# A change to a kernel

A Trainium2 kernel in Tile. Each change is traced through the code before it is run; then its result is given, and at the end why.

## The inputs

From the reference program:

~~~python
D_MODEL = 1024
BATCH = 1
SEQ = 1024
DEPTH = 1
DEC_BATCH = 8
DEC_SEQ = 8
PAST_LEN = 2048
PAGE_SIZE = 128
N_MEM = 256
MLA_HEADS = 8
QK_NOPE = 64
QK_ROPE = 32
V_HEAD = 64
Q_LORA = 256
KV_LORA = 128
MLA_W = MLA_HEADS * V_HEAD
MLA_SCALE = (QK_NOPE + QK_ROPE) ** -0.5
ROPE_BASE = 10000.0
RWKV_HEADS = 4
RWKV_N = 64
RWKV_W = RWKV_HEADS * RWKV_N
DECAY_LORA = 64
AAA_LORA = 64
SHIFT_COLS = 3 * RWKV_W + DECAY_LORA + AAA_LORA
GN_EPS = 64e-5
X_HEADS = 4
X_HEAD_DIM = 64
X_W = X_HEADS * X_HEAD_DIM
X_SCALE = X_HEAD_DIM ** -0.5
MIX_W = MLA_W + RWKV_W + X_W
IN_SPLITS = (Q_LORA, KV_LORA, QK_ROPE, MLA_W, SHIFT_COLS, RWKV_W, X_W, X_W)
IN_COLS = Q_LORA + KV_LORA + QK_ROPE + MLA_W + SHIFT_COLS + RWKV_W + X_W + X_W
Q_BLOCK = 128
RMS_EPS = 1e-6
NEG_INF = -1e30
kernel_name = 'hymba_mla_rwkv7_memory_decoder_step'
~~~

## The kernel

This version passes the check below. Parts that the changes do not touch are left out, as marked.

~~~python
from contextlib import ExitStack, nullcontext
import numpy as np
import concourse.bass as bass
import concourse.tile as tile
from concourse import mybir
from concourse.bass import ds
F32 = mybir.dt.float32
F32R = mybir.dt.float32r
BF16 = mybir.dt.bfloat16
I32 = mybir.dt.int32
AF = mybir.ActivationFunctionType
ALU = mybir.AluOpType
AX = mybir.AxisListType
PSUM = bass.MemoryType.PSUM
P = 128
D = 1024
SEQ = 1024
NS = 64
NT = SEQ + NS
DB, DT = 8, 8
KT = D // P
N_MEM = 256
PAST = 2048
PAGES = 16
RMS_EPS = 1e-6
GN_EPS = 64e-5
MLA_SCALE = 96.0 ** -0.5
NEG = -1e30
AH, NH, YA = 0, 1, 0
BEW = 3
MS, MT, MO, MP = 2, 1, 1, 3
AHEAD, QO = 0, range(8)
MMB = 2
SPS, SPT, PGB = 1, 1, 4
MB = (1, 2)
NHA = (0, 1, 3, 4, 6)
XB, NRB, SQB, ACP = 8, 4, 3, (5, 6, 7)
XS, OP = 2, 5
KVP, RWA = 3, 1
RB = dict(rwa=RWA, rwb=1, rwc=1, rwd=1)
CH = [(0, 384), (384, 768), (768, 1088)]
WCUT, NPB = 4, 1
NF, NE, NG = 39, 6, 45
FB, EWB, ZMB = 1, 2, 3
HS = 2
SEGS = (0, 1, 2, 3, 4, 5, 6, 7, None)
STB = 1
NNP = 1
FT, FP, FK, FB0 = 3, 2, 2, 4
SQD = 7
BCP, RPA = 0, 0
WPOOL = ()
E05 = float(np.exp(-0.5))
O_CQ, O_CKV, O_KR, O_GM, O_Z, O_GR, O_QX, O_GX = 0, 256, 384, 416, 928, 1824, 2080, 2336
def consts():
# ... lines 56 to 58 left out
    half = 16
    inv = 1.0 / (10000.0 ** (np.arange(half, dtype=f) * f(2.0 / 32)))
    pos = np.concatenate([np.arange(SEQ), PAST + np.tile(np.arange(DT), DB)]).astype(f)
# ... lines 62 to 86 left out
    cm = np.zeros((P, 2, 64), f)
# ... lines 88 to 119 left out
def layouts(a):
    A = {k: np.asarray(v) for k, v in a.items()}
# ... lines 122 to 126 left out
    def mt(c0, n):
        return w[:, c0:c0 + n * P].reshape(KT, P, n, P).transpose(2, 1, 0, 3)
# ... lines 129 to 165 left out
OUTS = [
# ... lines 167 to 171 left out
class K:
    pass
def mm3(nc, out, lh, ll, rh, rl, start, stop):
    nc.tensor.matmul(out, lhsT=lh, rhs=rh, start=start, stop=False)
    nc.tensor.matmul(out, lhsT=lh, rhs=rl, start=False, stop=False)
    nc.tensor.matmul(out, lhsT=ll, rhs=rh, start=False, stop=stop)
def build(tc, A, dbg=None, upto=99):
    nc = tc.nc
    g = K()
    with ExitStack() as ctx:
        per = ctx.enter_context(tc.tile_pool(name="per", bufs=1))
        g.ident = per.tile([P, P], F32, name="ident")
        g.gate_d = tc.dram_tile([8, P, NT], F32, name="gate_d")
        g.mix_d = tc.dram_tile([8, P, NT], F32, name="mix_d")
        g.qx_d = tc.dram_tile([2, P, NT], F32, name="qx_d")
        g.zm_d = tc.dram_tile([7, P, NT], F32, name="zm_d")
        g.kr_d = tc.dram_tile([5, P, 2, 4, P], F32, name="kr_d")
        g.kn_d = tc.dram_tile([5, P, 2, 4, P], F32, name="kn_d")
        g.bv_d = tc.dram_tile([5, P, 2, 256], F32, name="bv_d")
        g.mix_s = per.tile([P, 4, NS], F32, name="mix_s")
        g.cqs = per.tile([P, 2, NS], F32, name="cqs")
        g.cks = per.tile([P, NS], F32, name="cks")
        g.ckn = per.tile([NS, P], F32, name="ckn")
        g.kps = per.tile([32, NS], F32, name="kps")
        g.dC = per.tile([P, 2, 24], F32, name="dC")
        rsb, rps = phase_a(tc, A, g)
        phase_b(tc, A, g, rsb, rps)
def phase_a(tc, A, g):
    nc = tc.nc
    ident = g.ident
    with ExitStack() as ctx:
        sp = ctx.enter_context(tc.tile_pool(name="p1", bufs=1))
        pm = ctx.enter_context(tc.tile_pool(name="p1ps", bufs=1, space=PSUM))
        mm = lambda: pm.tile([P, 512], F32, name="mm", tag="mm", bufs=MMB)
        def right(name, n=3):
            q = tc.alloc_tile_pool(name=name, bufs=1, side="right")
            v = tc.alloc_tile_pool(name=name + "ps", bufs=1, side="right", space=PSUM)
            return q, v, lambda tag="ax", banks=n: v.tile([P, 512], F32, name=tag, tag=tag, bufs=banks)
        def drop(q, v):
            v.release()
            q.release()
        lng = sp.tile([P, KT], F32, name="lng")
        nc.sync.dma_start(out=lng, in_=A["lng"])
        xh = sp.tile([P, KT, NT], F32R, name="xh")
        xl = sp.tile([P, KT, NT], F32R, name="xl")
        ss = sp.tile([P, 9], F32, name="ss")
        inv = sp.tile([P, 9], F32, name="inv")
        rep = sp.tile([P, NT], F32, name="rep")
        nc.vector.memset(ss, 1.0)
        mu = sp.tile([P, 7], F32, name="mu")
        omu = sp.tile([P, 7], F32, name="omu")
        ssh = sp.tile([P, 7, 8], F32, name="ssh")
        shc = sp.tile([P, 7, 9], F32, name="shc")
        mpow = sp.tile([P, 1], F32, name="mpow")
        nc.vector.memset(mpow, -0.5)
        wp = tc.alloc_tile_pool(name="p1w", bufs=1)
# ... lines 228 to 230 left out
        def wtile(i, tag, dt):
            if 2 <= i < FT:
                return np_.tile([P, KT, P], dt, name="w" + tag, tag=f"{tag}{i}", bufs=1)
            return wp.tile([P, KT, P], dt, name="w" + tag, tag=tag, bufs=2)
        def wload(i, cut=1):
            t = wtile(i, "wr", F32)
            src = A[order[i][2]][order[i][3]]
            n = KT // cut
            for c in range(cut):
                nc.sync.dma_start(out=t[:, c * n:(c + 1) * n], in_=src[:, c * n:(c + 1) * n])
            wr[i] = t
        def rsqrt(out, ssum, n, cols):
            nc.gpsimd.tensor_scalar(out=out, in0=ssum, scalar1=1.0 / n, scalar2=RMS_EPS, op0=ALU.mult, op1=ALU.add)
            nc.gpsimd.tensor_tensor(out=out, in0=out, in1=mpow.broadcast_to([P, cols]), op=ALU.pow)
# ... lines 245 to 262 left out
        def chunks(i):
# ... lines 264 to 269 left out
            if kind == "z":
                zt = zp.tile([P, 1 + SEQ + 72], F32, name="zt", tag="zt", bufs=2)
# ... lines 272 to 274 left out
            for (a, b) in CH:
# ... lines 276 to 287 left out
                elif kind == "qx":
                    g2 = wp.tile([P, 384], F32, name="g2", tag="g2", bufs=2)
                    nc.vector.tensor_tensor(out=g2[:, :b - a], in0=ps[:, :b - a], in1=rep[:, a:b], op=ALU.mult)
                    nc.sync.dma_start(out=g.qx_d[j, :, a:b], in_=g2[:, :b - a])
                else:
                    g2 = wp.tile([P, 384], F32, name="g2", tag="g2", bufs=2)
                    nc.vector.tensor_tensor(out=g2[:, :b - a], in0=ps[:, :b - a], in1=rep[:, a:b], op=ALU.mult)
                    th = wp.tile([P, 384], F32, name="th", tag="th", bufs=2)
# ... lines 296 to 302 left out
            if kind == "z":
                nc.gpsimd.tensor_copy(out=shc[:, j, 0:1], in_=zt[:, SEQ:SEQ + 1])
                nc.gpsimd.tensor_copy(out=shc[:, j, 1:9], in_=zs[:, :, 8])
                zm = zp.tile([P, NT + 8], F32, name="zm", tag="zm", bufs=2)
# ... lines 307 to 312 left out
        def all_chunks():
            first = [chunks(i) for i in range(FT)]
            for i in range(3):
                if i == 0:
                    for j in range(FP * (KT // FK - 1)):
                        next(first[j % FP])
                for f in first:
                    next(f, None)
                    yield
            for i in range(FT, len(order)):
                yield from chunks(i)
                yield
        todo = all_chunks()
        done = [0]
        def fill(upto):
            while done[0] < upto:
                next(todo)
                done[0] += 1
        zp = tc.alloc_tile_pool(name="zp", bufs=1, side="right")
        np_, nps, pt = right("st", STB)
        fbank = lambda: nps.tile([P, 512], F32, name="fm", tag="fm", bufs=FB0)
        ones = np_.tile([P, 1], F32, name="ones")
        nc.vector.memset(ones, 1.0)
        for ci, (a, b) in enumerate(CH):
            t0 = 3 * ci
            ac = {}
            BCE = nc.gpsimd if BCP else nc.vector
            xvs = []
            def square(k):
                xv = xvs[k]
                eng = nc.gpsimd if k in ACP else nc.vector
                if eng not in ac:
                    ac[eng] = np_.tile([P, 384], F32, name="ac", tag=f"ac{len(ac)}", bufs=2)
                    nc.scalar.activation(out=ac[eng][:, :b - a], in_=xv, func=AF.Square)
                else:
                    sq = np_.tile([P, 384], F32, name="sq", tag="sq", bufs=SQB)
                    nc.scalar.activation(out=sq[:, :b - a], in_=xv, func=AF.Square)
                    eng.tensor_tensor(out=ac[eng][:, :b - a], in0=ac[eng][:, :b - a], in1=sq[:, :b - a], op=ALU.add)
            for k in range(KT):
                xs = np_.tile([P, 384], F32, name="xs", tag="xs", bufs=XB)
# ... lines 353 to 379 left out
            bc = np_.tile([P, 3, P], F32, name="bc", tag="bc", bufs=1)
# ... lines 381 to 389 left out
        mk = tc.alloc_tile_pool(name="mk", bufs=1)
        g.mkv = mk.tile([P, 2, 256], F32, name="mkv")
        g.bdh = mk.tile([P, 2, 512], F32R, name="bdh")
        g.bdl = mk.tile([P, 2, 512], F32R, name="bdl")
        kq = tc.alloc_tile_pool(name="kvt", bufs=1)
        kv = tc.alloc_tile_pool(name="kvtps", bufs=1, space=PSUM)
        with tc.issue_after(g.last):
            mem_kv(tc, A, g, kq, lambda: kv.tile([P, 512], F32, name="pk", tag="pk", bufs=2),
                   lambda: kv.tile([P, 512], F32, name="ax", tag="ax", bufs=1))
        drop(kq, kv)
        fill(NE)
        mq = tc.alloc_tile_pool(name="mem", bufs=1)
        mv = tc.alloc_tile_pool(name="memps", bufs=1, space=PSUM)
        bank = lambda: mv.tile([P, 512], F32, name="xS", tag="xS", bufs=XS)
        obank = lambda: mv.tile([P, 512], F32, name="xO", tag="xO", bufs=1)
# ... lines 405 to 411 left out
        sh = q.tile([9, 7 * P], F32, name="sh")
# ... lines 413 to 424 left out
        g.lat = tc.alloc_tile_pool(name="lat", bufs=1, side="right")
        g.lath = g.lat.tile([P, 3, SEQ], F32R, name="lath", tag="lath")
        g.latl = g.lat.tile([P, 3, SEQ], F32R, name="latl", tag="latl")
        g.krT = g.lat.tile([P, SEQ], F32, name="krT", tag="krT")
# ... lines 429 to 436 left out
        raq = tc.alloc_tile_pool(name="nraw", bufs=1, side="right")
        slot = lambda dt: raq.tile([P, O_GM], dt, name="nr", tag="nr", bufs=KT)
        raw = []
# ... lines 440 to 444 left out
        with tc.tile_pool(name="nat", bufs=1) as nq, tc.tile_pool(name="natps", bufs=1, space=PSUM) as nv:
            nw = nat_weights(nc, A, nq, raw, slot)
            natural(tc, A, g, nq, mm, lambda: nv.tile([P, 512], F32, name="ax", tag="ax", bufs=NPB), xh, xl, inv, rsqrt, nw)
        raq.release()
    return rq, rv
def nat_weights(nc, A, sp, raw, slot):
    W = O_GM
    w = K()
    w.h = sp.tile([P, KT, W], F32R, name="nh")
    w.l = []
    raw.append(sp.tile([P, W], F32, name="nr7", tag="nr7"))
# ... lines 456 to 464 left out
def natural(tc, A, g, sp, mm, pt, xh, xl, inv, rsqrt, nw):
    nc = tc.nc
    ident = g.ident
    W = O_GM
    nh, nl = nw.h, nw.l
    kvg = sp.tile([P, P], F32, name="kvg")
    nc.sync.dma_start(out=kvg, in_=A["kvg"])
    qng = sp.tile([P, 2], F32, name="qng")
    nc.sync.dma_start(out=qng, in_=A["qng"])
    rk = sp.tile([P, 9, 64], F32, name="rk")
    nc.sync.dma_start(out=rk, in_=A["ropek"])
    for t in range(9):
        n = P if t < 8 else NS
        c = slice(t * P, t * P + n)
        ps = mm()
        for k in range(KT):
            mm3(nc, ps[:n, :W], xh[:, k, c], xl[:, k, c], nh[:, k], nl[k], k == 0, k == KT - 1)
        nt = sp.tile([P, W], F32, name="nt", tag="nt", bufs=2)
        nc.scalar.activation(out=nt[:n], in_=ps[:n, :W], func=AF.Copy, scale=inv[:n, t:t + 1])
        jk = sp.tile([P, 256], F32, name="jk", tag="jk", bufs=1)
        s2 = sp.tile([P, 2], F32, name="s2", tag="s2", bufs=3)
# ... lines 486 to 491 left out
        cn = sp.tile([P, 256 + 128 + 128], F32, name="cn", tag="cn", bufs=2)
# ... lines 493 to 496 left out
        t1 = sp.tile([P, 32], F32, name="t1", tag="t1", bufs=2)
        nc.gpsimd.tensor_tensor(out=t1[:n, 0:16], in0=nt[:n, 400:416], in1=rk[:n, t, 32:48], op=ALU.mult)
        nc.gpsimd.tensor_tensor(out=t1[:n, 16:32], in0=nt[:n, 384:400], in1=rk[:n, t, 48:64], op=ALU.mult)
        t2 = sp.tile([P, 32], F32, name="t2", tag="t2", bufs=2)
# ... lines 501 to 507 left out
        if t < 8:
            nc.sync.dma_start(out=A["ckv_p"][0, 0, c], in_=cn[:, 256:384])
            nc.sync.dma_start(out=A["kpe_p"][0, 0, c], in_=cn[:, 384:416])
            lt = sp.tile([P, 4, P], F32, name="lt", tag="lt", bufs=2)
# ... lines 512 to 526 left out
def rwkv_vectors(tc, A, sp):
    nc = tc.nc
    r = K()
    hv = sp.tile([P, 7, 2], F32, name="hv")
    nc.sync.dma_start(out=hv, in_=A["hv"])
    r.wa = sp.tile([P, 256], F32, name="wa")
    nc.sync.dma_start(out=r.wa, in_=A["wa"])
    r.scan = sp.tile([P, 512], BF16, name="rscan")
    nc.vector.memset(r.scan, 1.0)
    nc.vector.memset(r.scan.rearrange("p (a b) -> p a b", b=64)[:, :, 0:1], 0.0)
    r.scan8 = sp.tile([P, 128], BF16, name="rscan8")
    nc.vector.memset(r.scan8, 1.0)
    nc.vector.memset(r.scan8.rearrange("p (a b) -> p a b", b=8)[:, :, 0:1], 0.0)
    c = sp.tile([P, 8, 2], F32, name="rwc")
# ... lines 541 to 550 left out
    blk = r.one = sp.tile([P, P], F32, name="rblk")
    nc.sync.dma_start(out=blk, in_=A["blk"])
    r.blk = sp.tile([P, 2, P], F32, name="rblk2")
# ... lines 554 to 556 left out
def rwkv_features(tc, A, g, r, sp, bank, s):
    nc = tc.nc
    smp = s is None
    N = 64 if smp else 256
    L = 8 if smp else 64
    nch = N // 64
    T = lambda shape, tag, bufs=FB, dt=F32: sp.tile(shape, dt, name="r_" + tag, tag=tag, bufs=bufs)
    ga = lambda t, n: t.rearrange("p (a n) -> p a n", n=n)
    H = (slice(0, 64), slice(64, 128))
# ... lines 566 to 571 left out
    NNE = nc.gpsimd if NNP else nc.vector
# ... lines 573 to 578 left out
        hc = slice(hp * P, (hp + 1) * P)
# ... lines 580 to 585 left out
    cs = T([P, 512], "cs")[:, :2 * N]
# ... lines 587 to 607 left out
    KR = T([P, 2, 4, 128], "KR", 2)[:, :, :nch]
# ... lines 609 to 625 left out
    KN = T([P, 2, 4, 2, 64], "KN", 2)[:, :, :nch]
# ... lines 627 to 637 left out
def rwkv_setup(tc, A, g, sp):
# ... lines 639 to 641 left out
    for n, shp in (("maskA", [P, 2, 2, 64]), ("maskC", [P, 2, 64]), ("bm", [P, 6]), ("delta", [P, 2, 2, 16]),
                   ("eye2", [P, 64]), ("tb", [P, 8]), ("hv", [P, 7, 2])):
        t = sp.tile(shp, F32, name="c_" + n)
# ... lines 645 to 647 left out
    r.mh = sp.tile([P, 1], F32, name="rmh")
    nc.vector.memset(r.mh, -0.5)
    r.S = None
def rwkv_seg(tc, A, g, sp, ps, s):
# ... lines 652 to 654 left out
    smp = s is None
    nch = 1 if smp else 2
    N = 64 * nch
    n2 = 2 * nch
    mi = 1 if smp else 0
    T = lambda shape, tag, bufs=1, dt=F32: sp.tile(shape, dt, name="r_" + tag, tag=tag, bufs=bufs)
    bank = lambda tag="rwb": ps.tile([P, 512], F32, name="rwps", tag=tag, bufs=RB[tag])
    ga = lambda t, n: t.rearrange("p (a n) -> p a n", n=n)
    H = (slice(0, 64), slice(64, 128))
    G = H[::-1]
    HP = [(hp, ch) for hp in range(2) for ch in range(nch)]
    i, c0, t0 = (4, 0, 0) if smp else (s // 2, 2 * (s % 2), 128 * (s % 2))
    tok = SEQ if smp else s * N
    KR = T([P, 2, 2, 128], "KR", 3)[:, :, :nch]
    nc.sync.dma_start(out=KR, in_=g.kr_d[i, :, :, c0:c0 + nch])
    KN = T([P, 2, 2, 128], "KN", 2)[:, :, :nch]
# ... lines 671 to 675 left out
    gt = T([P, 2, 128], "gt", 2)[:, :, :N]
    nc.sync.dma_start(out=gt, in_=g.gate_d[6:8, :, tok:tok + N].rearrange("j p n -> p j n"))
    AS = T([P, 2, 4, 128], "AS", 3)[:, :, :n2]
# ... lines 679 to 685 left out
    F = T([P, 4, 32], "F", 2)
# ... lines 687 to 696 left out
    nc.scalar.copy(out=Fx, in_=F2.rearrange("p c t -> p t c").unsqueeze(2).broadcast_to([P, 16, 8, 4]))
    NA = T([P, 544], "NA")
# ... lines 699 to 719 left out
    VU = T([P, 2, 4, 64], "VU", 2)[:, :, :n2]
# ... lines 721 to 727 left out
    for h in range(2):
        if h < NH:
            nc.scalar.copy(out=nat[:, h], in_=pn[h][:, :n2])
        else:
            nc.vector.tensor_copy(out=nat[:, h], in_=pn[h][:, :n2])
        nc.scalar.copy(out=VU[H[h], h], in_=pn[h][H[h], 4:4 + n2])
        nc.scalar.copy(out=ub[G[h]], in_=AS[G[h], h, :, 0:64])
    yield
    Z = T([P, 4, 64], "Z", 3)[:, :n2]
    fl = lambda t: t.rearrange("p a n -> p (a n)")
    nc.vector.transpose(out=fl(Z), in_=fl(Tm))
    def prod(lhs, rhs):
        p = ga(bank()[:, :64 * n2], 64)
        for c in range(n2):
            for h in H:
                nc.tensor.matmul(p[h, c], lhsT=lhs[h, c], rhs=rhs[h, c], start=True, stop=True)
        return p
    if not smp:
        for lv in range(2):
            C = T([P, 4, 64], "C", 1)
            nc.gpsimd.tensor_tensor(out=C, in0=ub, in1=r.maskC[:, lv].unsqueeze(1).broadcast_to([P, n2, 64]),
                                    op=ALU.mult)
            Pm = T([P, 4, 64], "Pm", 1)
            nc.scalar.copy(out=Pm, in_=prod(C, Tm))
            Z1 = T([P, 4, 64], "Z", 3)
            nc.vector.tensor_tensor(out=Z1, in0=prod(Pm, Z), in1=Z, op=ALU.add)
            Z = Z1
# ... lines 755 to 759 left out
        py = rwkv_sample_state(tc, A, g, bank, T, KR, nat, AS, VU, Z)
    Ss = []
    for ch in range(0 if smp else nch):
        S = r.S
# ... lines 764 to 776 left out
        W = T([P, 2, 64], "W", 2)
        nc.scalar.copy(out=W, in_=pW)
        for hp in range(2):
            c = hp * nch + ch
            for h in range(2):
                nc.tensor.matmul(pU[G[h], hp], lhsT=Z[G[h], c], rhs=W[G[h], hp], start=True, stop=True)
        cs = slice(ch, n2, nch)
        nc.vector.tensor_copy(out=VU[G[0], 0, cs], in_=pU[G[0]])
        nc.scalar.copy(out=VU[G[1], 1, cs], in_=pU[G[1]])
        for hp in range(2):
            c = hp * nch + ch
# ... lines 788 to 798 left out
    if not smp:
        py = ga(bank("rwd")[:, :64 * n2], 64)
        for c, (hp, ch) in enumerate(HP):
            S = Ss[ch]
# ... lines 803 to 819 left out
    for c in range(n2):
# ... lines 821 to 823 left out
        else:
            nc.vector.tensor_scalar(out=yn[:, c], in0=py[:, c], scalar1=mv[:, c, 0:1], scalar2=rs[:, 0, c:c + 1],
                                    op0=ALU.subtract, op1=ALU.mult)
    pt = ga(bank("rwd")[:, :2 * N], N)
    for c, (hp, ch) in enumerate(HP):
# ... lines 829 to 834 left out
    nc.gpsimd.tensor_tensor(out=yo, in0=yo, in1=bv, op=ALU.add)
    nc.gpsimd.tensor_tensor(out=yo, in0=yo, in1=gt, op=ALU.mult)
    nc.sync.dma_start(out=g.mix_d[4:6, :, tok:tok + N].rearrange("j p n -> p j n"), in_=yo)
    if s == 7:
        po = ga(bank()[:, :128], 64)
# ... lines 840 to 842 left out
        so = T([P, 2, 64], "S", 4)
        nc.scalar.copy(out=so, in_=po)
        nc.sync.dma_start(out=A["wkv_p"].rearrange("a b (c h) v k -> (a b h v) c k", c=2), in_=so)
def rwkv_sample_state(tc, A, g, bank, T, KR, nat, AS, VU, Z):
# ... lines 847 to 849 left out
    H = (slice(0, 64), slice(64, 128))
    G = H[::-1]
# ... lines 852 to 859 left out
    py = bank("rwa")[:, :128].rearrange("p (a n) -> p a n", a=2)
# ... lines 861 to 868 left out
    W = T([P, 2, 64], "W", 2)
    nc.scalar.copy(out=W, in_=pW)
    for hp in range(2):
        for h in range(2):
            nc.tensor.matmul(pU[G[h], hp], lhsT=Z[G[h], hp], rhs=W[G[h], hp], start=True, stop=True)
    nc.vector.tensor_copy(out=VU[G[0], 0], in_=pU[G[0]])
    nc.scalar.copy(out=VU[G[1], 1], in_=pU[G[1]])
    for hp in range(2):
        Rx = big()
# ... lines 878 to 885 left out
        for h in range(2):
            X = T([P, 8, 64], "VU", 2)
# ... lines 888 to 898 left out
        so = T([P, 8, 64], "KR", 3)
        nc.scalar.copy(out=so, in_=po.rearrange("p (b k) -> p b k", k=64))
        nc.sync.dma_start(out=A["wkv_s"][0, :, 2 * hp:2 * hp + 2].rearrange("b h v k -> (h v) b k"), in_=so)
    return py
def mem_kv(tc, A, g, sp, two, bank):
    nc = tc.nc
    ident = g.ident
    mng = sp.tile([P, KT], F32, name="mng")
    nc.sync.dma_start(out=mng, in_=A["mng"])
    ss = sp.tile([P, 2], F32, name="mss")
    mh = sp.tile([P, 1], F32, name="mmh")
    nc.vector.memset(mh, -0.5)
    for t in range(2):
        xn = sp.tile([P, D], F32, name="mxn", tag="mxn", bufs=1)
# ... lines 913 to 917 left out
    for k in range(KT):
        mr = sp.tile([P, N_MEM], F32, name="mr", tag="mr", bufs=2)
        nc.sync.dma_start(out=mr, in_=A["memT"][k])
        mth = sp.tile([P, N_MEM], F32R, name="mth", tag="mth", bufs=2)
        mtl = sp.tile([P, N_MEM], F32R, name="mtl", tag="mtl", bufs=2)
        nc.scalar.activation(out=mth, in_=mr, func=AF.Copy, scale=mng[:, k:k + 1])
        nc.vector.scalar_tensor_tensor(out=mtl, in0=mr, scalar=mng[:, k:k + 1], in1=mth.bitcast(F32),
                                       op0=ALU.mult, op1=ALU.subtract)
        wr = sp.tile([P, 512], F32, name="mwr", tag="mwr", bufs=2)
        nc.sync.dma_start(out=wr, in_=A["wmem"][k])
        wh = sp.tile([P, 512], F32R, name="mwh", tag="mwh", bufs=2)
        wl = sp.tile([P, 512], F32R, name="mwl", tag="mwl", bufs=2)
        nc.gpsimd.tensor_copy(out=wh, in_=wr)
        nc.vector.tensor_tensor(out=wl, in0=wr, in1=wh.bitcast(F32), op=ALU.subtract)
        for t in range(2):
            c = slice(t * P, (t + 1) * P)
            mm3(nc, pk[t], mth[:, c], mtl[:, c], wh, wl, k == 0, k == KT - 1)
    kn = sp.tile([P, 2, 256], F32, name="mkn")
    for t in range(2):
# ... lines 937 to 946 left out
    for h in range(2):
        q, c = slice(h * 64, h * 64 + 64), slice(h * 256, h * 256 + 256)
        nc.scalar.copy(out=g.bdh[q, :, c], in_=pt[q])
        nc.vector.tensor_tensor(out=g.bdl[q, :, c], in0=pt[q], in1=g.bdh[q, :, c].bitcast(F32), op=ALU.subtract)
def mem_prompt(tc, A, g, sp, bank, obank):
    nc = tc.nc
    kv, bdh, bdl = g.mkv, g.bdh, g.bdl
    ident = g.ident
    for qb in range(8):
        c = slice(qb * P, (qb + 1) * P)
        qh = sp.tile([P, 2, P], F32R, name="xqh", tag="mth", bufs=1)
        ql = sp.tile([P, 2, P], F32R, name="xql", tag="mtl", bufs=1)
        qr = sp.tile([P, 2, P], F32, name="xqr", tag="mr", bufs=2)
        nc.sync.dma_start(out=qr, in_=g.qx_d[:, :, c].rearrange("j p n -> p j n"))
        nc.gpsimd.tensor_copy(out=qh, in_=qr)
        nc.gpsimd.tensor_tensor(out=ql, in0=qr, in1=qh.bitcast(F32), op=ALU.subtract)
        nm = sp.tile([P, 4], F32, name="xnm", tag="xnm", bufs=2)
        sm = sp.tile([P, 4], F32, name="xsm", tag="xsm", bufs=2)
        Pt = sp.tile([P, 4, 256], F32, name="xP", tag="mP", bufs=MB[0])
        for hp in range(2):
            ps = bank()
            mm3(nc, ps, qh[:, hp], ql[:, hp], bdh[:, hp], bdl[:, hp], True, True)
            ps = ps.rearrange("p (h m) -> p h m", h=2)
            nc.vector.tensor_reduce(out=nm[:, 2 * hp:2 * hp + 2], in_=ps, axis=AX.X, op=ALU.max, negate=True)
# ... lines 971 to 975 left out
        rb = sp.tile([P, 4, 64], F32, name="xrb", tag="xrb", bufs=1)
# ... lines 977 to 980 left out
        for hp in range(2):
# ... lines 982 to 985 left out
            PT = sp.tile([P, 2, 2, P], F32, name="xPT", tag="mPT", bufs=MB[1])
            if hp:
                nc.scalar.copy(out=PT, in_=pt)
            else:
                nc.vector.tensor_copy(out=PT, in_=pt)
# ... lines 991 to 997 left out
        o = sp.tile([P, 2, P], F32, name="xo", tag="mo", bufs=2)
        nc.scalar.copy(out=o, in_=po[:, 0])
        nc.vector.tensor_tensor(out=o, in0=po[:, 1], in1=o, op=ALU.mult)
        nc.sync.dma_start(out=g.mix_d[6:8, :, c].rearrange("j p n -> p j n"), in_=o)
def mem_sample(tc, A, g, sp, bank, obank):
    nc = tc.nc
    ident = g.ident
    qs = sp.tile([P, 2, NS], F32, name="qxs")
    nc.sync.dma_start(out=qs, in_=g.qx_d[:, :, SEQ:NT].rearrange("j p n -> p j n"))
    qb = sp.tile([P, 2, 8, 4, 8], F32, name="sqb")
    nc.gpsimd.memset(qb, 0.0)
    for hp in range(2):
        for h in range(2):
            q = slice(h * 64, h * 64 + 64)
            nc.gpsimd.tensor_copy(out=qb[q, hp, :, 2 * hp + h],
                                  in_=qs[q, hp].rearrange("p (b t) -> p b t", t=8))
    po = obank()
    for gr in range(2):
        ps = bank()
        for i in range(4):
            b = gr * 4 + i
            kt = sp.tile([P, 2, 256], F32, name="skt", tag="skt", bufs=2)
# ... lines 1020 to 1023 left out
        nm = sp.tile([P, 2], F32, name="snm", tag="snm", bufs=2)
        nc.vector.tensor_reduce(out=nm[:, 0:1], in_=ps[:, :256], axis=AX.X, op=ALU.max, negate=True)
        Pt = sp.tile([P, 256], F32, name="sP", tag="sP", bufs=1)
# ... lines 1027 to 1032 left out
        PT = sp.tile([P, 2, 4, 4, 8], F32, name="sPT", tag="sPT", bufs=1)
        nc.vector.tensor_copy(out=PT.rearrange("p m b h t -> p (m b h t)"), in_=pt[:, :256])
        for i in range(4):
            b = gr * 4 + i
            vt = sp.tile([P, 2, 256], F32, name="svt", tag="skt", bufs=2)
# ... lines 1038 to 1045 left out
    o = sp.tile([P, 2, NS], F32, name="smo")
    nc.vector.tensor_copy(out=o, in_=po[:, :128].rearrange("p (a n) -> p a n", a=2))
    nc.sync.dma_start(out=g.mix_d[6:8, :, SEQ:NT].rearrange("j p n -> p j n"), in_=o)
def mla_sample(tc, A, g, sp, banks):
    nc = tc.nc
# ... lines 1051 to 1055 left out
    css = sp.tile([P, 2, NS], F32, name="css")
    nc.sync.dma_start(out=css, in_=A["cs"][:, :, SEQ:NT].rearrange("a p n -> p a n"))
    sel = sp.tile([P, 2, 32], F32, name="sel")
    nc.sync.dma_start(out=sel, in_=A["sel"])
    wuk = sp.tile([P, 4, P], F32, name="wukT")
    nc.sync.dma_start(out=wuk, in_=A["wukT"])
    smask = sp.tile([P, 4, 64], F32, name="smask")
    nc.sync.dma_start(out=smask, in_=A["smask"])
    ptab = sp.tile([1, DB * PAGES], I32, name="ptab")
    nc.sync.dma_start(out=ptab, in_=A["pt"])
    pq = bank().rearrange("p (a h n) -> p a h n", a=2, h=4)
    for hp in range(4):
        w = sp.tile([P, 2, 256], F32, name="swq", tag="a2", bufs=4)
# ... lines 1069 to 1073 left out
    Q = sp.tile([P, 2, 4, NS], F32, name="sQs", tag="a2", bufs=4)
    for a in range(2):
        nc.vector.tensor_tensor(out=Q[:, a], in0=pq[:, a], in1=css[:, a].unsqueeze(1).broadcast_to([P, 4, NS]),
                                op=ALU.mult)
    qpe = sp.tile([P, 4, 8, 8, 8], F32, name="sqpe")
    nc.gpsimd.memset(qpe, 0.0)
    qlat = sp.tile([P, 8, 8, 8], F32, name="sqlat")
    bht = lambda t, a: t.rearrange("p b (h a) t -> p b h a t", a=2)[:, :, :, a]
    hbt = lambda t: t.rearrange("p (h b t) -> p b h t", h=4, b=8)
    for a in range(2):
# ... lines 1084 to 1088 left out
        for hp in range(4):
            q = slice(a * 64, a * 64 + 64)
            nc.tensor.matmul(pl[:, hp * 64:(hp + 1) * 64], lhsT=wuk[q, hp], rhs=Q[q, a, hp], start=True, stop=True)
        for rep in range(4):
            q = slice(rep * 32, rep * 32 + 32)
            nc.vector.tensor_copy(out=bht(qpe[q, rep], a), in_=hbt(pp[q, :256]))
        nc.vector.tensor_copy(out=bht(qlat, a), in_=hbt(pl[:, :256]))
    nm = sp.tile([P, 4, 5], F32, name="smx")
    sm = sp.tile([P, 4, 5], F32, name="ssm")
    on = sp.tile([P, 4, P], F32, name="son")
    Pn = sp.tile([P, 4, 64], F32, name="sPn")
    ps = bank()
    for q in range(4):
        for i in range(2):
            b, rows = 2 * q + i, slice(i * 64, i * 64 + 64)
            nc.tensor.matmul(ps[rows, q * 64:(q + 1) * 64], lhsT=fl(qlat[:, b]), rhs=g.cks, start=True, stop=False)
            nc.tensor.matmul(ps[rows, q * 64:(q + 1) * 64], lhsT=fl(qpe[0:32, 0, b]), rhs=g.kps, start=False, stop=True)
# ... lines 1106 to 1111 left out
    PTn = sp.tile([64, 4, P], F32, name="sPTn", tag="a2", bufs=4)
# ... lines 1113 to 1119 left out
    oT = sp.tile([P, 8, 8, 8], F32, name="soT")
    for q in range(4):
        po = obank()
        for qd in range(4):
            pg = []
            for i in range(2):
                f = sp.tile([P, 4 * 288 + 4], F32, name="pg", tag="pg", bufs=PGB)
# ... lines 1127 to 1129 left out
                for j in range(4):
                    eng = nc.gpsimd if i else nc.sync
                    v = eng.value_load(ix[0:1, j:j + 1], min_val=0, max_val=A["pool"].shape[0] - 1)
                    eng.dma_start(out=t[:, j], in_=A["pool"][ds(v, 1)].rearrange("o p c -> (o p) c"))
                pg.append(t)
            ps = bank()
            for i in range(2):
                b, rows = 2 * q + i, slice(i * 64, i * 64 + 64)
                nc.tensor.matmul(ps[rows], lhsT=fl(qlat[:, b]), rhs=pg[i][:, :, 0:128], start=True, stop=False)
            psv = ps.rearrange("p (g k n) -> p g k n", g=4, k=4)
            for kb in range(4):
                for i in range(2):
                    b, rows = 2 * q + i, slice(i * 64, i * 64 + 64)
                    nc.tensor.matmul(psv[rows, :, kb], lhsT=fl(qpe[:, kb, b]), rhs=pg[i][:, :, 256:288], start=False,
                                     stop=kb == 3)
            nc.vector.tensor_reduce(out=nm[:, q, qd:qd + 1], in_=ps, axis=AX.X, op=ALU.max, negate=True)
            Pt = sp.tile([P, 512], F32, name="spP", tag="spP", bufs=2)
# ... lines 1147 to 1150 left out
            PT = sp.tile([P, 4, P], F32, name="spPT", tag="spPT", bufs=2)
            nc.scalar.copy(out=PT, in_=pt.rearrange("p (a b) -> p a b", a=4))
            for j in range(4):
                for i in range(2):
                    nc.tensor.matmul(po[i * 64:i * 64 + 64, qd * P:(qd + 1) * P], lhsT=PT[:, j, i * 64:i * 64 + 64],
                                     rhs=pg[i][:, j, 128:256], start=j == 0, stop=j == 3)
        m = sp.tile([P, 2], F32, name="scm", tag="scm", bufs=2)
        w = sp.tile([P, 5], F32, name="scw", tag="scw", bufs=2)
        ws = sp.tile([P, 5], F32, name="scs", tag="scs", bufs=2)
# ... lines 1160 to 1165 left out
        oc = sp.tile([P, 5, P], F32, name="soc", tag="a4", bufs=3)
        nc.vector.tensor_tensor(out=oc[:, 0:4], in0=po.rearrange("p (a b) -> p a b", a=4),
                                in1=w[:, 0:4].unsqueeze(2).broadcast_to([P, 4, P]), op=ALU.mult)
        nc.vector.tensor_scalar_mul(oc[:, 4], on[:, q], w[:, 4:5])
        pt = tbank()
        for j in range(5):
            nc.tensor.matmul(pt[:, :P], lhsT=oc[:, j], rhs=ident, start=j == 0, stop=j == 4)
        nc.scalar.copy(out=oT[:, :, 2 * q:2 * q + 2].rearrange("p h b t -> p b h t"),
                       in_=pt[:, :P].rearrange("p (b h t) -> p b h t", b=2, h=8))
    wuv = sp.tile([P, 512], F32, name="swuv", tag="a2", bufs=4)
# ... lines 1176 to 1182 left out
def mla_prompt(tc, A, g, sp, ps, more):
    nc = tc.nc
    ident = g.ident
    sbank = lambda: ps.tile([P, 512], F32, name="mS", tag="mS", bufs=MS)
    turn = [0]
    def bank():
        turn[0] += 1
        if more and turn[0] % 2:
            return more[0].tile([P, 512], F32, name="mT", tag="mT2", bufs=1)
        return ps.tile([P, 512], F32, name="mT", tag="mT", bufs=MT)
    obank = lambda: ps.tile([P, 512], F32, name="mO", tag="mO", bufs=MO)
    CH2 = [(0, 512), (512, 1024)]
    idb = sp.tile([P, P], BF16, name="idb")
    nc.vector.tensor_copy(out=idb, in_=ident)
    cm = sp.tile([P, P], F32, name="cmf")
    nc.sync.dma_start(out=cm, in_=A["causal"])
    cmb = sp.tile([P, P], BF16, name="cmb")
    nc.vector.tensor_copy(out=cmb, in_=cm)
    cs = sp.tile([P, 2, SEQ], F32, name="cs")
    nc.sync.dma_start(out=cs, in_=A["cs"][:, :, 0:SEQ].rearrange("a p n -> p a n"))
    def wsplit(name, src, shape, tag, bufs):
        raw = sp.tile(shape, F32, name=name + "r", tag="wraw", bufs=2)
        nc.sync.dma_start(out=raw, in_=src)
        h = sp.tile(shape, F32R, name=name + "h", tag=tag + "h", bufs=bufs)
        l = sp.tile(shape, F32R, name=name + "l", tag=tag + "l", bufs=bufs)
        nc.gpsimd.tensor_copy(out=h, in_=raw)
        nc.vector.tensor_tensor(out=l, in0=raw, in1=h.bitcast(F32), op=ALU.subtract)
        return h, l
    lat = [(g.lath[:, j], g.latl[:, j]) for j in range(3)]
    (ckh, ckl) = lat[2]
    kpT = g.krT
    wkh, wkl = wsplit("wuk", A["wuk"], [P, 512], "wuk", 1)
    kh = [sp.tile([P, SEQ], F32R, name=f"keh{a}") for a in range(2)]
    kl = [sp.tile([P, SEQ], F32R, name=f"kel{a}") for a in range(2)]
    for a in range(2):
        q = slice(64 - a * 64, 128 - a * 64)
        nc.scalar.copy(out=kh[a][q], in_=kpT[q])
        nc.vector.tensor_tensor(out=kl[a][q], in0=kpT[q], in1=kh[a][q].bitcast(F32), op=ALU.subtract)
    for hp in range(4):
        if hp == HS:
            yield
        if hp % 2 == 0:
            wvh, wvl = wsplit("wuv", A["wuv"][:, hp * P:(hp + 2) * P], [P, 256], "wuv", 1)
            V = sp.tile([P, 8, 256], F32, name="V", tag="V", bufs=1)
            for t in range(0, 8, 2):
                p = sbank()
                for i in range(2):
                    c = slice((t + i) * P, (t + i + 1) * P)
                    mm3(nc, p[:, i * 256:(i + 1) * 256], ckh[:, c], ckl[:, c], wvh, wvl, True, True)
                nc.scalar.copy(out=V[:, t:t + 2].rearrange("p a n -> p (a n)"), in_=p)
        wqh, wql = wsplit("wuq", A["wuq"][:, hp], [P, 2, 256], "wuq", 1)
        qh, ql = [], []
        for (c0, c1) in CH2:
            p = sbank()
            mm3(nc, p, wkh[:, hp * P:(hp + 1) * P], wkl[:, hp * P:(hp + 1) * P], ckh[:, c0:c1], ckl[:, c0:c1], True, True)
            for a in range(2):
                q = slice(a * 64, a * 64 + 64)
                nc.scalar.copy(out=kh[a][q, c0:c1], in_=p[q])
                nc.vector.tensor_tensor(out=kl[a][q, c0:c1], in0=p[q], in1=kh[a][q, c0:c1].bitcast(F32),
                                        op=ALU.subtract)
        for a in range(2):
            h_ = sp.tile([P, SEQ], F32R, name="qeh", tag="qeh", bufs=2)
            l_ = sp.tile([P, SEQ], F32R, name="qel", tag="qel", bufs=2)
            for (c0, c1) in CH2:
                p = sbank()
                for k in range(2):
                    mm3(nc, p, wqh[:, k, a * P:(a + 1) * P], wql[:, k, a * P:(a + 1) * P],
                        lat[k][0][:, c0:c1], lat[k][1][:, c0:c1], k == 0, k == 1)
                f = sp.tile([P, 512], F32, name="qf", tag="qf", bufs=2)
                nc.vector.tensor_tensor(out=f, in0=p, in1=cs[:, a, c0:c1], op=ALU.mult)
                nc.scalar.copy(out=h_[:, c0:c1], in_=f)
                nc.gpsimd.tensor_tensor(out=l_[:, c0:c1], in0=f, in1=h_[:, c0:c1].bitcast(F32), op=ALU.subtract)
            qh.append(h_)
            ql.append(l_)
        def scores(qb):
            c = slice(qb * P, (qb + 1) * P)
            n = (qb + 1) * P
            nm = sp.tile([P, 2, 3], F32, name="mnm", tag="mnm", bufs=3)
            sm = sp.tile([P, 2, 3], F32, name="msm", tag="msm", bufs=3)
# ... lines 1262 to 1264 left out
            for a in range(2):
                Pt = sp.tile([P, SEQ], F32, name="mP", tag="mP", bufs=MP)
                S = []
                for i in range(nh):
                    c0 = i * 512
                    m = min(512, n - c0)
                    w = slice(c0, c0 + max(256, m))
                    s = sbank()
                    o = s[:, :max(256, m)]
                    last = i == nh - 1
                    nc.tensor.matmul(o, lhsT=qh[a][:, c], rhs=kh[a][:, w], start=True, stop=False)
                    nc.tensor.matmul(o, lhsT=qh[a][:, c], rhs=kl[a][:, w], start=False, stop=False)
                    nc.tensor.matmul(o, lhsT=ql[a][:, c], rhs=kh[a][:, w], start=False, stop=not last)
                    if last:
                        nc.tensor.matmul(s[:, m - P:m], lhsT=idb, rhs=cmb, start=False, stop=True)
# ... lines 1280 to 1291 left out
            rb = sp.tile([P, 2, 64], F32, name="mrb", tag="mrb", bufs=2)
            nc.gpsimd.tensor_copy(out=rb, in_=sm.unsqueeze(2).broadcast_to([P, 2, 64]))
            return Pts, rb
        def outputs(qb, Pts, rb, po, gt):
            nc.tensor.transpose(po[:, 0, qb % 2], rb.rearrange("p a b -> p (a b)"), ident)
            for k0 in range(0, qb + 1, 4):
                k1 = min(qb + 1, k0 + 4)
                PTs = []
                for a in range(2):
# ... lines 1301 to 1303 left out
                    PT = sp.tile([P, 512], F32, name="mPT", tag="mPT", bufs=4)
                    w = (k1 - k0) * P
                    if a:
                        nc.scalar.copy(out=PT[:, :w], in_=pt[:, :w])
                    else:
                        nc.vector.tensor_copy(out=PT[:, :w], in_=pt[:, :w])
# ... lines 1310 to 1315 left out
            if qb % 2:
                nc.vector.tensor_tensor(out=gt, in0=po[:, 0], in1=gt, op=ALU.mult)
                nc.vector.tensor_tensor(out=gt, in0=po[:, 1], in1=gt, op=ALU.mult)
                nc.sync.dma_start(out=g.mix_d[hp, :, (qb - 1) * P:(qb + 1) * P], in_=gt.rearrange("p a n -> p (a n)"))
        held = None
        for qb in QO:
            if qb % 2 == 0:
                po = obank().rearrange("p (a q n) -> p a q n", a=2, q=2)
                gt = sp.tile([P, 2, P], F32, name="mg", tag="mg", bufs=2)
                nc.sync.dma_start(out=gt.rearrange("p a n -> p (a n)"), in_=g.gate_d[hp, :, qb * P:(qb + 2) * P])
            new = (qb, *scores(qb), po, gt)
            if held and AHEAD:
                outputs(*held)
# ... lines 1329 to 1333 left out
def phase_b(tc, A, g, rsb, rps):
    nc = tc.nc
    p3 = tc.alloc_tile_pool(name="p3", bufs=1)
    pv = tc.alloc_tile_pool(name="p3ps", bufs=1, space=PSUM)
    more = []
    mla = mla_prompt(tc, A, g, p3, pv, more)
    next(mla)
    rps.release()
    rsb.release()
    pv2 = tc.alloc_tile_pool(name="p3ps2", bufs=1, space=PSUM)
# ... lines 1344 to 1346 left out
    q = tc.alloc_tile_pool(name="smp", bufs=1, side="right")
    v = tc.alloc_tile_pool(name="smpps", bufs=1, side="right", space=PSUM)
    mla_sample(tc, A, g, q, lambda tag, n: v.tile([P, 512], F32, name="s" + tag, tag=tag, bufs=n))
    pv2.release()
    pv.release()
    p3.release()
    with tc.tile_pool(name="p4", bufs=1) as sp, tc.tile_pool(name="p4ps", bufs=1, space=PSUM) as ps:
        out_proj(tc, A, g, sp, ps, w)
# ... lines 1355 to 1358 left out
def wout_load(tc, nc, A, g):
    w = K()
    w.a = tc.alloc_tile_pool(name="wo", bufs=1, side="right")
    w.slot = lambda dt: w.a.tile([P, D], dt, name="wo", tag="wo", bufs=6)
    w.last = lambda dt: g.lat.tile([P, D], dt, name="wo6", tag="krT", bufs=1)
    w.raw, w.h, w.l = [], [], []
    for j in range(6):
        w.raw.append(w.slot(F32))
        nc.sync.dma_start(out=w.raw[j], in_=A["wout"][:, j])
    w.raw.append(w.last(F32))
    nc.sync.dma_start(out=w.raw[6], in_=A["wout"][:, 6])
    h = g.lat.tile([P, 3, D], F32R, name="woh", tag="lath", bufs=1)
    l = g.lat.tile([P, 3, D], F32R, name="wol", tag="latl", bufs=1)
    w.h = [h[:, 0], h[:, 1], h[:, 2], l[:, 0]]
    for j in range(4):
        w.l.append(l[:, 1 + j] if j < 2 else w.slot(F32R))
        wout_split(nc, w, j)
        if j == 0:
            w.raw.append(w.slot(F32))
            nc.sync.dma_start(out=w.raw[7], in_=A["wout"][:, 7])
    return w
def wout_split(nc, w, j):
    nc.scalar.copy(out=w.h[j], in_=w.raw[j])
    nc.vector.tensor_tensor(out=w.l[j], in0=w.raw[j], in1=w.h[j].bitcast(F32), op=ALU.subtract)
def out_proj(tc, A, g, sp, ps, w):
    nc = tc.nc
    mh = sp.tile([P, 1], F32, name="fmh")
    nc.vector.memset(mh, -0.5)
    fg = sp.tile([P, D], F32, name="fg")
    w.h += [sp.tile([P, D], F32R, name=f"woh{j}") for j in range(4, 8)]
    yp = A["y_prompt"].rearrange("a t d -> (a t) d")
    ys = A["y_sample"].rearrange("a t d -> (a t) d")
    def mixed(t):
        n = P if t < 8 else NS
        c = slice(t * P, t * P + n)
        mxh = sp.tile([P, 8, P], F32R, name="mxh", tag="mxh", bufs=2)
        mxl = sp.tile([P, 8, P], F32R, name="mxl", tag="mxl", bufs=2)
        mx = sp.tile([P, 8, P], F32, name="mx", tag="mx", bufs=2)
        gt = sp.tile([P, 6, NS], F32, name="gt", tag="gt", bufs=2)
        x = sp.tile([P, D], F32, name="xr", tag="xr", bufs=2)
        nc.sync.dma_start(out=x[:n], in_=A["xn"][c])
        if t < 8:
            nc.sync.dma_start(out=mx, in_=g.mix_d[:, :, c].rearrange("j p n -> p j n"))
            gm = gt[:, 0:4].rearrange("p (a b) n -> p a (b n)", a=2)
            nc.sync.dma_start(out=gm, in_=g.gate_d[4:6, :, c].rearrange("j p n -> p j n"))
        else:
            nc.sync.dma_start(out=gt, in_=g.gate_d[0:6, :, c].rearrange("j p n -> p j n"))
            nc.sync.dma_start(out=mx[:, 4:8, :n], in_=g.mix_d[4:8, :, c].rearrange("j p n -> p j n"))
            nc.vector.tensor_tensor(out=mx[:, 0:4, :n], in0=g.mix_s, in1=gt[:, 0:4], op=ALU.mult)
            gm = gt[:, 4:6]
        nc.gpsimd.tensor_tensor(out=mx[:, 6:8, :n], in0=mx[:, 6:8, :n], in1=gm, op=ALU.mult)
        for j in (slice(0, 6), slice(6, 8)):
            nc.scalar.copy(out=mxh[:, j, :n], in_=mx[:, j, :n])
            nc.vector.tensor_tensor(out=mxl[:, j, :n], in0=mx[:, j, :n], in1=mxh[:, j, :n].bitcast(F32), op=ALU.subtract)
        return mxh, mxl, x
    order = list(range(7)) + [8, 7]
    tiles = {0: mixed(0)}
    for j in range(4, 8):
        w.l.append(w.slot(F32R) if j < 7 else w.last(F32R))
        wout_split(nc, w, j)
    nc.sync.dma_start(out=fg, in_=A["fg"])
    for i, t in enumerate(order):
        mxh, mxl, x = tiles.pop(t)
        if i + 1 < 9:
            tiles[order[i + 1]] = mixed(order[i + 1])
        jk = sp.tile([P, D], F32, name="fj", tag="fj", bufs=2)
        s2 = sp.tile([P, 3], F32, name="fs", tag="fs", bufs=3)
        sm = s2[:, 2:3]
        bank = lambda: ps.tile([P, 512], F32, name="op", tag="op", bufs=OP)
        H = [slice(0, 512), slice(512, 1024)]
        n, dst = (P, yp[t * P:(t + 1) * P]) if t < 8 else (NS, ys)
        for h, hc in enumerate(H):
            p = bank()
            for j in range(8):
                mm3(nc, p[:n], mxh[:, j, :n], mxl[:, j, :n], w.h[j][:, hc], w.l[j][:, hc], j == 0, j == 7)
            nc.vector.tensor_tensor(out=x[:n, hc], in0=p[:n], in1=x[:n, hc], op=ALU.add)
            nc.scalar.activation(out=jk[:n, hc], in_=x[:n, hc], func=AF.Square, accum_out=s2[:n, h:h + 1])
        nc.gpsimd.tensor_tensor(out=sm[:n], in0=s2[:n, 0:1], in1=s2[:n, 1:2], op=ALU.add)
        nc.gpsimd.tensor_scalar(out=sm[:n], in0=sm[:n], scalar1=1.0 / D, scalar2=RMS_EPS, op0=ALU.mult, op1=ALU.add)
        nc.gpsimd.tensor_tensor(out=sm[:n], in0=sm[:n], in1=mh[:n], op=ALU.pow)
        for hc in H:
            nc.vector.scalar_tensor_tensor(out=jk[:n, hc], in0=x[:n, hc], scalar=sm[:n], in1=fg[:n, hc], op0=ALU.mult,
                                           op1=ALU.mult)
            nc.sync.dma_start(out=dst[:, hc], in_=jk[:n, hc])
def kernel(**inputs):
    import concourse.bacc as bacc
    from concourse.bass_utils import run_bass_kernel_spmd
    arrays = {**layouts(inputs), **consts()}
    nc = bacc.Bacc("TRN2", target_bir_lowering=False, num_devices=1)
    aps, feed = {}, {}
    for k, v in arrays.items():
        aps[k] = nc.dram_tensor("in_" + k, v.shape, mybir.dt.from_np(v.dtype), kind="ExternalInput").ap()
        feed["in_" + k] = v
    for k, s in OUTS:
        aps[k] = nc.dram_tensor("out_" + k, s, F32, kind="ExternalOutput").ap()
    with tile.TileContext(nc, schedule_with_timeline_sim=True) as tc:
        build(tc, aps)
    r = run_bass_kernel_spmd(nc, [feed], core_ids=[0])
    return tuple(r.results[0]["out_" + k] for k, _ in OUTS)
~~~

## The check

Each version is built for the chip and then run in the instruction-level simulator with its race detector on. The run must end, and the outputs must be finite and agree with the reference within bounds. A version can fail by a data race, a semaphore race, a deadlock, NaN or inf, wrong values, a read of memory that it has not written, or a refusal by the build. The simulator fills memory that was never written with NaN and refuses most reads of bytes that still belong to an earlier tile. Tile gives a tile its slot at its first write; tiles of one tag take their slots in the order in which the code first writes them, while other ready work may be reordered; a deadlock over slots is found when the kernel is built.

## Change 1, to the kernel above

~~~diff
--- before.py
+++ after.py
@@ -1163,7 +1163,7 @@
         nc.vector.tensor_reduce(out=m[:, 1:2], in_=ws, axis=AX.X, op=ALU.add)
         nc.vector.reciprocal(out=m[:, 1:2], in_=m[:, 1:2])
         nc.vector.tensor_scalar_mul(w, w, m[:, 1:2])
-        oc = sp.tile([P, 5, P], F32, name="soc", tag="a4", bufs=3)
+        oc = sp.tile([P, 5, P], F32, name="soc", tag="a4", bufs=2)
         nc.vector.tensor_tensor(out=oc[:, 0:4], in0=po.rearrange("p (a b) -> p a b", a=4),
                                 in1=w[:, 0:4].unsqueeze(2).broadcast_to([P, 4, P]), op=ALU.mult)
         nc.vector.tensor_scalar_mul(oc[:, 4], on[:, q], w[:, 4:5])
@@ -1194,11 +1194,12 @@
     CH2 = [(0, 512), (512, 1024)]
     idb = sp.tile([P, P], BF16, name="idb")
     nc.vector.tensor_copy(out=idb, in_=ident)
-    cm = sp.tile([P, P], F32, name="cmf")
+    cm = sp.tile([P, P], F32, name="cmf", tag="mrb", bufs=2)
     nc.sync.dma_start(out=cm, in_=A["causal"])
     cmb = sp.tile([P, P], BF16, name="cmb")
     nc.vector.tensor_copy(out=cmb, in_=cm)
-    cs = sp.tile([P, 2, SEQ], F32, name="cs")
+    cs = sp.tile([P, 2, SEQ], F32, name="cs", tag="cs", bufs=1)
+    g.mxl0 = sp.tile([P, 8, P], F32R, name="mxl0")
     nc.sync.dma_start(out=cs, in_=A["cs"][:, :, 0:SEQ].rearrange("a p n -> p a n"))
     def wsplit(name, src, shape, tag, bufs):
         raw = sp.tile(shape, F32, name=name + "r", tag="wraw", bufs=2)
@@ -1212,8 +1213,8 @@
     (ckh, ckl) = lat[2]
     kpT = g.krT
     wkh, wkl = wsplit("wuk", A["wuk"], [P, 512], "wuk", 1)
-    kh = [sp.tile([P, SEQ], F32R, name=f"keh{a}") for a in range(2)]
-    kl = [sp.tile([P, SEQ], F32R, name=f"kel{a}") for a in range(2)]
+    kh = [sp.tile([P, SEQ], F32R, name=f"keh{a}", tag=f"keh{a}", bufs=1) for a in range(2)]
+    kl = [sp.tile([P, SEQ], F32R, name=f"kel{a}", tag=f"kel{a}", bufs=1) for a in range(2)]
     for a in range(2):
         q = slice(64 - a * 64, 128 - a * 64)
         nc.scalar.copy(out=kh[a][q], in_=kpT[q])
@@ -1349,9 +1350,9 @@
     mla_sample(tc, A, g, q, lambda tag, n: v.tile([P, 512], F32, name="s" + tag, tag=tag, bufs=n))
     pv2.release()
     pv.release()
+    with tc.tile_pool(name="p4ps", bufs=1, space=PSUM) as ps:
+        out_proj(tc, A, g, p3, ps, w)
     p3.release()
-    with tc.tile_pool(name="p4", bufs=1) as sp, tc.tile_pool(name="p4ps", bufs=1, space=PSUM) as ps:
-        out_proj(tc, A, g, sp, ps, w)
     v.release()
     q.release()
     w.a.release()
@@ -1378,27 +1379,42 @@
             nc.sync.dma_start(out=w.raw[7], in_=A["wout"][:, 7])
     return w
 def wout_split(nc, w, j):
-    nc.scalar.copy(out=w.h[j], in_=w.raw[j])
-    nc.vector.tensor_tensor(out=w.l[j], in0=w.raw[j], in1=w.h[j].bitcast(F32), op=ALU.subtract)
+    h, l, r = w.h[j], w.l[j], w.raw[j]
+    for a, b, c in zip(h, (l[:, :512], l[:, 512:]), (r[:, :512], r[:, 512:])) if isinstance(h, list) else [(h, l, r)]:
+        nc.scalar.copy(out=a, in_=c)
+        nc.vector.tensor_tensor(out=b, in0=c, in1=a.bitcast(F32), op=ALU.subtract)
 def out_proj(tc, A, g, sp, ps, w):
     nc = tc.nc
+    def tile(tag, bufs=1, shape=(P, D), dt=F32):
+        return sp.tile(list(shape), dt, name="o_" + tag, tag=tag, bufs=bufs)
     mh = sp.tile([P, 1], F32, name="fmh")
     nc.vector.memset(mh, -0.5)
-    fg = sp.tile([P, D], F32, name="fg")
-    w.h += [sp.tile([P, D], F32R, name=f"woh{j}") for j in range(4, 8)]
+    h = tile("cs", 1, (P, 2, D), F32R)
+    half = lambda t, hc: t[hc.start // 512] if isinstance(t, list) else t[:, hc]
+    w.h += [h[:, 0], h[:, 1]] + [[tile(n, 2, (P, 512), F32R) for a in range(2)] for n in ("wraw", "qf")]
     yp = A["y_prompt"].rearrange("a t d -> (a t) d")
     ys = A["y_sample"].rearrange("a t d -> (a t) d")
+    turn = [0]
     def mixed(t):
         n = P if t < 8 else NS
         c = slice(t * P, t * P + n)
-        mxh = sp.tile([P, 8, P], F32R, name="mxh", tag="mxh", bufs=2)
-        mxl = sp.tile([P, 8, P], F32R, name="mxl", tag="mxl", bufs=2)
-        mx = sp.tile([P, 8, P], F32, name="mx", tag="mx", bufs=2)
-        gt = sp.tile([P, 6, NS], F32, name="gt", tag="gt", bufs=2)
-        x = sp.tile([P, D], F32, name="xr", tag="xr", bufs=2)
+        x = tile("keh%d" % (turn[0] % 2))
+        gt = tile("mPT", 4, (P, 6, NS))
+        S4 = (P, 4, P)
+        if turn[0]:
+            J = (slice(0, 6), slice(6, 8))
+            mxh, mxl, mx = tile("qeh", 2, (P, 8, P), F32R), tile("qel", 2, (P, 8, P), F32R), tile("mP", MP, (P, 8, P))
+            part = lambda t, j: t[:, j]
+        else:
+            J = (slice(0, 4), slice(4, 6), slice(6, 8))
+            mxh, mx = [tile(n, 1, S4, F32R) for n in ("wuqh", "wuql")], [tile(n, 1, S4) for n in ("wukh", "wukl")]
+            mxl = g.mxl0
+            part = lambda t, j: t[j.start // 4][:, j.start % 4:(j.stop - 1) % 4 + 1] if isinstance(t, list) else t[:, j]
+        turn[0] += 1
         nc.sync.dma_start(out=x[:n], in_=A["xn"][c])
         if t < 8:
-            nc.sync.dma_start(out=mx, in_=g.mix_d[:, :, c].rearrange("j p n -> p j n"))
+            for j in (slice(0, 4), slice(4, 8)):
+                nc.sync.dma_start(out=part(mx, j), in_=g.mix_d[j, :, c].rearrange("j p n -> p j n"))
             gm = gt[:, 0:4].rearrange("p (a b) n -> p a (b n)", a=2)
             nc.sync.dma_start(out=gm, in_=g.gate_d[4:6, :, c].rearrange("j p n -> p j n"))
         else:
@@ -1406,22 +1422,26 @@
             nc.sync.dma_start(out=mx[:, 4:8, :n], in_=g.mix_d[4:8, :, c].rearrange("j p n -> p j n"))
             nc.vector.tensor_tensor(out=mx[:, 0:4, :n], in0=g.mix_s, in1=gt[:, 0:4], op=ALU.mult)
             gm = gt[:, 4:6]
-        nc.gpsimd.tensor_tensor(out=mx[:, 6:8, :n], in0=mx[:, 6:8, :n], in1=gm, op=ALU.mult)
-        for j in (slice(0, 6), slice(6, 8)):
-            nc.scalar.copy(out=mxh[:, j, :n], in_=mx[:, j, :n])
-            nc.vector.tensor_tensor(out=mxl[:, j, :n], in0=mx[:, j, :n], in1=mxh[:, j, :n].bitcast(F32), op=ALU.subtract)
-        return mxh, mxl, x
+        m = part(mx, J[-1])[:, :, :n]
+        nc.gpsimd.tensor_tensor(out=m, in0=m, in1=gm, op=ALU.mult)
+        for j in J:
+            nc.scalar.copy(out=part(mxh, j)[:, :, :n], in_=part(mx, j)[:, :, :n])
+            nc.vector.tensor_tensor(out=part(mxl, j)[:, :, :n], in0=part(mx, j)[:, :, :n],
+                                    in1=part(mxh, j)[:, :, :n].bitcast(F32), op=ALU.subtract)
+        row = lambda t: (lambda j: part(t, slice(j, j + 1))[:, 0, :n])
+        return row(mxh), row(mxl), x
     order = list(range(7)) + [8, 7]
     tiles = {0: mixed(0)}
     for j in range(4, 8):
         w.l.append(w.slot(F32R) if j < 7 else w.last(F32R))
         wout_split(nc, w, j)
+    fg = tile("V")
     nc.sync.dma_start(out=fg, in_=A["fg"])
     for i, t in enumerate(order):
         mxh, mxl, x = tiles.pop(t)
         if i + 1 < 9:
             tiles[order[i + 1]] = mixed(order[i + 1])
-        jk = sp.tile([P, D], F32, name="fj", tag="fj", bufs=2)
+        jk = tile("kel%d" % (i % 2))
         s2 = sp.tile([P, 3], F32, name="fs", tag="fs", bufs=3)
         sm = s2[:, 2:3]
         bank = lambda: ps.tile([P, 512], F32, name="op", tag="op", bufs=OP)
@@ -1430,7 +1450,7 @@
         for h, hc in enumerate(H):
             p = bank()
             for j in range(8):
-                mm3(nc, p[:n], mxh[:, j, :n], mxl[:, j, :n], w.h[j][:, hc], w.l[j][:, hc], j == 0, j == 7)
+                mm3(nc, p[:n], mxh(j), mxl(j), half(w.h[j], hc), w.l[j][:, hc], j == 0, j == 7)
             nc.vector.tensor_tensor(out=x[:n, hc], in0=p[:n], in1=x[:n, hc], op=ALU.add)
             nc.scalar.activation(out=jk[:n, hc], in_=x[:n, hc], func=AF.Square, accum_out=s2[:n, h:h + 1])
         nc.gpsimd.tensor_tensor(out=sm[:n], in0=s2[:n, 0:1], in1=s2[:n, 1:2], op=ALU.add)
~~~

### Trace

**Step 1. The diff in order.**
- `mla_sample`: `oc`, tag "a4", `bufs` 3 to 2. The pool is `smp`, SBUF, right side.
- `mla_prompt`: `cm` moves to tag "mrb". `cs` gets tag "cs". `g.mxl0`, [P,8,P] F32R, is new in `p3`. `keh0/1` and `kel0/1` get explicit tags.
- `phase_b`: `out_proj` now receives `p3`, and `p3.release()` moves behind it. The pool `p4` disappears; `p4ps` stays.
- `wout_split`: accepts a pair of half tiles for `w.h[j]`.
- `out_proj`: a helper `tile`, and its buffers are placed on tags "cs", "wraw", "qf", "keh", "kel", "mPT", "qeh", "qel", "mP", "wuqh", "wuql", "wukh", "wukl" and "V".
- `mixed`: the first call uses split tiles. The `mx` load becomes two DMAs, and results are returned as row functions.
- Main loop: `fg` on "V", `jk` on `kel`, and the matmul operands come through `mxh(j)`, `mxl(j)` and `half`.

**Step 2. `oc` with two slots.** The loop over `q` has four trips. Trip 0 takes slot 0, trip 1 slot 1, and trip 2 needs slot 0 back. The last readers of trip 0 are `nc.tensor.matmul(pt[:, :P], lhsT=oc[:, j], ...)`, all earlier in the code and independent of trip 2. Two slots give less overlap but no cycle on these lines. Any other "a4" tile lies in the left-out lines of `mla_sample`, so that part is not judged.

**Step 3. `cm` on "mrb".** `cm` is 128 × 4 = 512 B; `rb` is 2 × 64 × 4 = 512 B, also `bufs=2`. `cm` is written by its DMA and read only by `nc.vector.tensor_copy(out=cmb, in_=cm)`. The scores matmul reads `cmb`, not `cm`. The third tile of the tag, the second `rb`, needs only that copy finished, so the tag closes.

**Step 4. Do the reused slots hold the new shapes?**
- "cs": [P,2,1024] against (P,2,D), both 8192 B.
- "wraw" and "qf": 2048 B; the halves (P,512) are 2048 B, two tiles over two slots each.
- "wuqh/l": [P,2,256], 2048 B; `S4` = 4 × 128 × 4 = 2048 B. "wukh/l": 2048 B likewise.
- "keh", "kel", "qeh", "qel", "mP": 4096 B; the new tiles are 4096 B.
- "mPT": 2048 B against 6 × 64 × 4 = 1536 B.
- "V": 8192 B against 4096 B for `fg`.

No slot grows, and every `bufs` equals the old count.

**Step 5. Does the space still suffice?** In bytes per partition, from the printed tiles with small ones padded to 32:
- `p3`: `idb`/`cmb` 512, cs 8192, wraw 4096, wuk 4096, keh/kel 16384, wuv 2048, V 8192, wuq 4096, qeh/qel 16384, qf 4096, mP 12288, mrb 1024, mPT 8192, mg 2048, statistics 192. That is 91840, plus mxl0 4096, `fmh` 32 and `fs` 96: 96064.
- `lat` 24576 + 4096 = 28672; `wo` 24576; `per` about 3264.
- `smp`: css 512, sel 256, wuk 2048, smask 1024, ptab 512, a2 8192, qpe 8192, qlat 2048, smx/ssm 192, son 2048, sPn 1024, oT 2048, pg 4 × 4640 = 18560, spP 4096, spPT 4096, small 192, a4 5120: 60160.

The sum is 212736. The Trainium skill's SBUF page gives about 208 KiB usable, 212992, so 256 B remain. The change itself adds 4096 + 128 − 512 − 2560 = 1152. This is very close, and unseen tiles in `mla_sample` or `scores` could tip it; the printed total fits. The other overlap, `p3` with `rsb` before `rsb.release()`, grows by 3712 and cannot be summed from the printed lines.

**Step 6. Pool lifetimes.** Is any tile used after its pool goes? `g.mxl0` belongs to `p3`, which now lives until `out_proj` returns. `pv2` and `pv` are released before `p4ps` opens, as PSUM needs: `OP` = 5 banks are asked for after those are freed. The old prompt tiles have their last readers earlier in the code, and the new tiles on their tags inherit those dependencies. The removed `p4` carried a wait on the whole of `p3`; the waits per slot replace it.

**Step 7. Indices of the first `mixed` call (t = 0, n = 128).** `part(mx, slice(0,4))` gives `t[0][:, 0:4]`; `slice(4,8)` gives `t[1][:, 0:(7 % 4)+1]` = `[0:4]`. The J pieces: (0,4) gives tile 0 whole; (4,6) gives `t[1][:, 0:2]`; (6,8) gives `t[1][:, 2:4]`. `m` is [P,2,128], and `gm` is `gt[:,0:4]` rearranged to [P,2,128], written by its DMA. `mxl0` gets 0:4, 4:6 and 6:8, so all rows are written before any matmul. `row` at j = 5 reads `t[1][:, 1:2][:, 0]`, and at j = 7 reads `t[1][:, 3:4][:, 0]`; these match.

**Step 8. Later calls.** A middle trip, t = 4: `turn` is 4, `x` on keh0, and `part` is a plain slice; two DMAs fill all eight rows. t = 8 is the eighth call, `turn` 7, so `mx` is one tile and `mx[:, 4:8, :n]` is valid. Rows 0 to 3 come from `g.mix_s` times `gt`, and `n` = 64 bounds every read. The last, t = 7, is `turn` 8, `x` on keh0. Row 8 is never treated with the list form, so that question closes.

**Step 9. Can slots wait in a circle?** At iteration i, `mixed` for i+1 needs keh((i+1)%2), held by position i−1, whose output DMA and final vector work are already issued in the code. At i = 1 it asks keh0, held by position 0, finished at i = 0. `jk` on kel(i%2) needs position i−2. "qeh" and "qel" have two slots for one current and one next tile; "mP" has three. No new holder is awaited by an earlier one.

**Step 10. Weights.** `w.h` enters with four items and gains `h[:,0]`, `h[:,1]`, a "wraw" pair and a "qf" pair, so 4 to 7 exist. `wout_split(6)` zips the pair with columns :512 and 512:, copies and subtracts both. `half(w.h[6], hc)` takes item `hc.start // 512`, 0 or 1. The loop `for h, hc` rebinds `h`, but the list already holds the views. Weights `l[4..6]` take the slots of `raw[3..5]`, and `l[7]` takes krT from `raw[6]`, with unchanged order: split 6 reads `raw[6]` before `l[7]` is written.

**Step 11. Operands and names.** The high parts are F32R outputs of ScalarE and the low parts F32R outputs of VectorE, in SBUF. In `mixed`, GpSimd touches only SBUF `mx` and `gt`. The local `tile` shadows the module only inside `out_proj`, which does not use the module. `fg` is allocated and loaded before the loop reads it.

**Step 12. Weighing.** No ordering, index or dtype fault was found. The riskiest new access is `g.mxl0`, written late and read by row; `for j in J:` with pieces 0:4, 4:6, 6:8 closes it. The remaining risk is a refusal for space, with 256 B left on the printed total and the "a4" count in unseen lines. The forecast is that the version passes.

Verdict before the run: it passes the check (chance of passing: 81 in 100).

### Result

The version passed the check.

## Why change 1 passed

A near version was refused by the build:

~~~text
ValueError: Not enough space for pool "smp" with 58.75 kb per partition, max_allocated=0 in MemoryType.SB. There was 58.34375 kb per partition left
  Pool allocated at kernel.py:1348
  line 1475, in kernel: build(tc, aps)
  line 181, in build: with ExitStack() as ctx:
~~~

From that version to this one:

~~~diff
--- before.py
+++ after.py
@@ -1195,5 +1195,5 @@
     idb = sp.tile([P, P], BF16, name="idb")
     nc.vector.tensor_copy(out=idb, in_=ident)
-    cm = sp.tile([P, P], F32, name="cmf")
+    cm = sp.tile([P, P], F32, name="cmf", tag="mrb", bufs=2)
     nc.sync.dma_start(out=cm, in_=A["causal"])
     cmb = sp.tile([P, P], BF16, name="cmb")
~~~

The tightest place is SBUF when pool "smp" is opened beside `p3`, with `lat`, `wo` and `per` still held. The change adds `g.mxl0` (8 × 128 × 4 = 4096 B) to `p3`. It pays partly with `bufs=2` on "a4", which removes one 2560 B slot from "smp", and with `tag="mrb", bufs=2` on `cm`.

The near version differs only in that last line. Its `cm` kept a 512 B slot of its own, and the build refused "smp": 58.75 kb is 60160 B, 58.34375 kb is 59744 B, so 416 B were missing. Sharing "mrb" returns 512 B, leaving 60256 B for 60160 B, a margin of 96 B. The rule, from the message, is that a pool must fit in what is left per partition. By the same arithmetic a third "a4" slot would need 62720 B and not fit (not run).

The sharing is sound: `cm` and `rb` are both 512 B, and `cm` has one reader, `nc.vector.tensor_copy(out=cmb, in_=cm)`. Later score matmuls read `cmb`. The third tile of the tag, the second `rb`, therefore waits only on that early copy. The kernel before the change also gave `cm` its own slot; the absence of `g.mxl0` protected it.

On a chip. No chip run of this version is shown, and a pass in the simulator leaves that open.

The trace in hindsight. The forecast was right. Step 5 decided it, with step 3 showing the shared tag to be safe. Step 5's total of 60160 B for "smp" is exactly the 58.75 kb in the message, which settles its doubt about unseen tiles in `mla_sample` and step 12's about the "a4" count: they add nothing to that total.

Step 5 is false at "so 256 B remain", repeated in step 12 as "256 B left": the message's figures leave 59744 + 512 − 60160 = 96 B. The 160 B difference comes from something the printed tiles do not show.

The pass also settles the `rsb` overlap that step 5 could not sum. Step 2 left other "a4" tiles unjudged because their lines are left out.

To carry over. When a change adds a persistent tile to a nearly full SBUF and pays by sharing tags or dropping slots, total in bytes every pool live together, and check that each shared tile's last reader comes before its slot is needed again.
